# A change to a kernel

A Trainium2 kernel in raw Bass. Each change is traced through the code before it is run; then its result is given, and at the end why.

## The inputs

From the reference program:

~~~python
D_MODEL = 1024
BATCH = 1
SEQ = 512
DEPTH = 1
DEC_BATCH = 8
DEC_SEQ = 16
PAST_LEN = 512
CHUNK = 64
N_PREV_CHUNKS = 8
BAND = (N_PREV_CHUNKS + 1) * CHUNK
SSM_WIDTH = D_MODEL // 2
SSM_GROUP = 16
SSM_GROUPS = SSM_WIDTH // SSM_GROUP
SSM_STATE = 64
ATT_WIDTH = D_MODEL - SSM_WIDTH
ATT_HEAD_DIM = 64
ATT_HEADS = ATT_WIDTH // ATT_HEAD_DIM
REL_CLIP = 128
N_MEM = 256
MEM_HEADS = 4
MEM_HEAD_DIM = D_MODEL // MEM_HEADS
N_GROUPS = 4
EXPERTS_PER_GROUP = 8
N_EXPERTS = N_GROUPS * EXPERTS_PER_GROUP
TOP_K = 2
D_FF_EXPERT = D_MODEL // 4
EPS = 1e-6
F32 = jnp.float32
NEG_INF = -1e30
kernel_name = 'hymba_s5_chunkband_hmoe_stream_step'
~~~

The reference program's inputs, by name, type and shape:

~~~text
x_prompt: float32 [1, 512, 1024]
x_sample: float32 [8, 16, 1024]
mem_prompt: float32 [1, 256, 1024]
cache_attn_k: float32 [1, 8, 512, 8, 64]
cache_attn_v: float32 [1, 8, 512, 8, 64]
state_ssm_re: float32 [1, 8, 32, 64]
state_ssm_im: float32 [1, 8, 32, 64]
cache_mem_k: float32 [1, 8, 256, 4, 256]
cache_mem_v: float32 [1, 8, 256, 4, 256]
norm_mix: float32 [1, 1024]
w_in: float32 [1, 1024, 2048]
ssm_lambda_re: float32 [1, 32, 64]
ssm_lambda_im: float32 [1, 32, 64]
ssm_log_step: float32 [1, 32]
ssm_b_re: float32 [1, 32, 64, 16]
ssm_b_im: float32 [1, 32, 64, 16]
ssm_c_re: float32 [1, 32, 16, 64]
ssm_c_im: float32 [1, 32, 16, 64]
ssm_d: float32 [1, 512]
w_glu: float32 [1, 512, 1024]
att_q_gain: float32 [1, 64]
att_k_gain: float32 [1, 64]
att_rel_bias: float32 [1, 8, 257]
out_norm_ssm: float32 [1, 512]
out_norm_att: float32 [1, 512]
w_out: float32 [1, 1024, 1024]
norm_mem: float32 [1, 1024]
mem_in_norm: float32 [1, 1024]
w_mem_q: float32 [1, 1024, 1024]
w_mem_k: float32 [1, 1024, 1024]
w_mem_v: float32 [1, 1024, 1024]
w_mem_o: float32 [1, 1024, 1024]
mem_q_gain: float32 [1, 256]
mem_k_gain: float32 [1, 256]
norm_ffn: float32 [1, 1024]
router_g_w: float32 [1, 1024, 4]
router_g_b: float32 [1, 4]
router_e_w: float32 [1, 4, 1024, 8]
router_e_b: float32 [1, 4, 8]
exp_w_gate: float32 [1, 32, 1024, 256]
exp_w_up: float32 [1, 32, 1024, 256]
exp_w_down: float32 [1, 32, 256, 1024]
~~~

## The kernel

This version passes the check below. Parts that the changes do not touch are left out, as marked.

~~~python
from contextlib import ExitStack
import numpy as np
import concourse.bass as bass
from concourse import mybir
F32 = mybir.dt.float32
U32 = mybir.dt.uint32
I32 = mybir.dt.int32
ALU = mybir.AluOpType
ACT = mybir.ActivationFunctionType
AXX = mybir.AxisListType.X
P = 128
D = 1024
KT = D // P
TP, TS = 512, 128
NT = (TP + TS) // P
T = NT * P
NB, SQ = 8, 16
HD, NH = 64, 8
AW = NH * HD
NPAIR = NH // 2
CH = 64
REL = 128
G, GC, GS = 32, 16, 64
GP = G // 2
L = 8
NCH = T // L
PCH = TP // L
HALVES = 2
HP = GP // HALVES
NM, MH, MD = 256, 4, 256
NG, EPG = 4, 8
NE = NG * EPG
FF = 256
EPS = 1e-6
NEG = -1e30
CAP = 104
NBLK = -(-T // CAP)
NOV = (2 * T) // CAP - 1
NU = NE + NOV
TWO_PI_HI = 6.28125
TWO_PI_LO = 0.0019353071795864769
GELU_C = 0.7978845608028654
ROUND = 12582912.0
PROMPT_UNITS = [(t, h) for t in range(NT - 1) for h in range(NH)]
MEM_UNITS = [(t, h) for t in range(NT - 1) for h in range(MH)]
BAND_UNITS = len(PROMPT_UNITS) + NB
FILL = [[[], [("v", 3), ("v", 4), ("mk", 0), ("mk", 1)], []],
        [[("mk", 2), ("mk", 3)], [("mv", 0), ("mv", 1), ("mv", 2)], [("mv", 3)]]]
def pe_order():
    o = [("u", t) for t in range(NT)]
    for i in range(10):
        o.append(("qk", i))
        if i >= 2:
            o.append(("qkT", i - 2))
    o += [("v", 0), ("qkT", 8), ("v", 1), ("qkT", 9), ("v", 2)]
    o += [("UT", i) for i in range(8)]
    for hf in range(HALVES):
        o += [("G", 4 * hf + i) for i in range(4)]
        o += FILL[hf][0]
        o += [("K", 4 * hf + i) for i in range(4)]
        o += [("V", 4 * hf + i) for i in range(4)]
        o += FILL[hf][1]
        o += [("Y", 4 * hf + i) for i in range(4)]
        o += [("YT", 4 * hf + i) for i in range(4)]
        o += FILL[hf][2]
    for c in range(4):
        o += [("gg", c), ("gv", c)]
    o += [("S", 0), ("S", 1)]
    o += [("gs", c) for c in range(4)]
    n = len(PROMPT_UNITS)
    for i in range(n + 4):
        if 2 <= i < n:
            o.append(("S", i))
        if 0 <= i - 2 < n:
            o.append(("PT", i - 2))
        if i >= 4 and (i - 4) % 2 == 1 and i - 4 < n:
            o.append(("PV", (i - 4) // 2))
    for b in range(NB + 3):
        if b < NB:
            o += [("sA", b), ("sB", b)]
        if 0 <= b - 1 < NB:
            o += [("sPa", b - 1), ("sPb", b - 1)]
        if 0 <= b - 2 < NB:
            o.append(("sPV", b - 2))
        if 0 <= b - 3 < NB:
            o.append(("sO", b - 3))
    for t in range(NT + 1):
        if t < NT:
            for c in range(2):
                o += [("oS", 2 * t + c), ("oA", 2 * t + c)]
        if t == 0:
            o.append(("ss", 0))
        if t >= 1:
            o += [("x1T", 2 * t - 2), ("x1T", 2 * t - 1)]
    o += [("mkT", i) for i in range(4)]
    for i in range(12):
        if i < 10:
            o.append(("mq", i))
        if i >= 2:
            o.append(("mqT", i - 2))
    n = len(MEM_UNITS)
    for i in range(n + 3):
        if i < n:
            o.append(("mS", i))
        if 0 <= i - 2 < n:
            o.append(("mPT", i - 2))
        if 0 <= i - 3 < n:
            o.append(("mPV", i - 3))
    for i in range(7):
        if i < 4:
            o.append(("mS", n + i))
        if 0 <= i - 1 < 4:
            o.append(("mPT", n + i - 1))
        if 0 <= i - 2 < 4:
            o += [("smPV", 2 * (i - 2)), ("smPV", 2 * (i - 2) + 1)]
        if 0 <= i - 3 < 4:
            o += [("smT", 2 * (i - 3)), ("smT", 2 * (i - 3) + 1)]
    for t in range(NT + 3):
        if t < NT:
            o += [("mo", 2 * t), ("mo", 2 * t + 1)]
        if 0 <= t - 1 < NT:
            o += [("x2T", 2 * t - 2), ("x2T", 2 * t - 1)]
        if 0 <= t - 2 < NT:
            o.append(("rt", t - 2))
        if t >= 3:
            o.append(("rtT", t - 3))
    o += [("rank", 0), ("tab", 0)]
    return o
ORDER = pe_order()
NUMBER = {key: n for n, key in enumerate(ORDER)}
KINDS = sorted({k for k, _ in ORDER})
W_SLOT = {0: 0, 1: 1, 2: 2, 3: 0, 5: 2, 6: 0, 7: 2, 8: 0, 4: 2, 9: 1, 10: 0, 11: 2, 12: 1, 13: 0, 14: 2}
W_LOADS = list(W_SLOT)
W_AFTER = {3: ("u", 4), 5: None, 6: ("v", 4), 7: ("mk", 1), 8: ("mk", 3), 4: ("mv", 1), 9: ("mv", 3), 10: ("mv", 3),
           11: ("ss", 0), 12: ("oA", 8), 13: ("oA", 9), 14: ("mq", 8)}
def w_count(u):
    before = W_LOADS[:W_LOADS.index(u) + 1]
    return sum(W_SLOT[i] == W_SLOT[u] for i in before)
HT = 12288
QT = HT + KT * T
KTO = QT + NPAIR * T
VR = KTO + NPAIR * T
CONST = VR + NT * AW
R = CONST + 2560
WORDS = R + 25472
def program(nc, x_t, x_rows, mem_t, mem_rows, dense_w, exp_gu, exp_dn, ck_t, cv, cmk_t, cmv, cols, k_gain, mk_gain,
            router_w, router_b, ssm_small, ssm_bc, ssm_d, ssm_s0, rel_rev,
            y_out, k_out, v_out, mk_out, mv_out, s_out):
    ctx = ExitStack()
    with ctx:
        arena = ctx.enter_context(nc.sbuf_tensor("arena", [P, WORDS], F32))
        banks = ctx.enter_context(nc.psum_tensor("banks", [P, 8, 512], F32))
        slot_idx = ctx.enter_context(nc.sbuf_tensor("slot_idx", [P, 2 * NT], U32))
        tok_idx = ctx.enter_context(nc.sbuf_tensor("tok_idx", [P, NU], U32))
        ov_regs = ctx.enter_context(nc.sbuf_tensor("ov_regs", [P, NOV + 1], I32))
        u_dram = nc.dram_tensor("u_scratch", [T, 512], F32)
        e_dram = nc.dram_tensor("bias_scratch", [NH, P, 385], F32)
        mk_dram = nc.dram_tensor("memory_key_scratch", [NM, D], F32)
        xn_dram = nc.dram_tensor("xn_scratch", [T, D], F32)
        moe_dram = nc.dram_tensor("moe_scratch", [NU * CAP, D], F32)
        def at(off, *dims, p0=0, p1=P):
            n = int(np.prod(dims))
            v = arena[p0:p1, off:off + n]
            if len(dims) == 1:
                return v
            names = "abcd"[:len(dims)]
            s = " ".join(names)
            return v.rearrange(f"p ({s}) -> p {s}", **{k: d for k, d in zip(names, dims)})
        def sem(name):
            return ctx.enter_context(nc.semaphore(name))
        def spread(ap, shape):
            return ap.to_broadcast(shape)
        W = [at(4096 * s, 4096) for s in range(3)]
        def wdense(u):
            return W[W_SLOT[u]]
        hT = at(HT, KT, T)
        qT = at(QT, NPAIR, T)
        kT = at(KTO, NPAIR, T)
        v_rows = at(VR, NT, AW)
        pos = [CONST]
        def const(*dims):
            off = pos[0]
            pos[0] += int(np.prod(dims))
            assert pos[0] <= R
            return at(off, *dims)
        ident = const(P)
        tri = const(P)
        ones = const(P)
        colc = const(56)
        norm_mix, norm_mem, mem_in_norm, norm_ffn = (colc[:, 8 * i:8 * i + 8] for i in range(4))
        out_ssm, out_att = colc[:, 32:36], colc[:, 36:40]
        q_gain, mq_gain = colc[:, 40:41], colc[:, 41:43]
        bias_far = colc[:, 43:44]
        mq_gain4 = colc[:, 44:48]
        minus_half = const(48)
        kg = const(HD)
        mkg = const(MD)
        rw = const(KT, NG + NE)
        rb = const(NG + NE)
        bias_s = const(144)
        bias_new = const(240)
        ssx, rstd_x = const(NT), const(NT)
        ssm_, rstd_m = const(2), const(2)
        ss1, rstd_1 = const(NT), const(NT)
        ss2, rstd_2 = const(NT), const(NT)
        ssg, rstd_g = const(2 * NT), const(2 * NT)
        iota_slot = const(max(CAP, NU))
        iota32, iota4 = iota_slot[:, 0:NE], iota_slot[:, 0:NG]
# ... lines 209 to 219 left out
        U = at(R + 2560, G, L * GC, p1=NCH)
        Yh = at(R + 2560, L, 256, p1=NCH)
        Gm = at(R + 4608, HP, 2, P)
        UT = at(R + 6656, G, NCH)
        BL = [at(R + 9216 + 1024 * i, HP, L, GC) for i in range(2)]
# ... lines 225 to 235 left out
        def small(*dims, **k):
            off = spos[0]
            spos[0] += int(np.prod(dims))
            assert spos[0] <= R + 23424
            return at(off, *dims, **k)
# ... lines 241 to 265 left out
        PT = [at(HT + 1920 + 640 * i, 5, P) for i in range(4)]
# ... lines 267 to 281 left out
        def mem_loads(b):
            return (NB // 2 if b % 4 < 2 else 0) + b // 4 + 1
# ... lines 284 to 287 left out
        def rt(*dims):
            off = rpos[0]
            rpos[0] += int(np.prod(dims))
            assert rpos[0] <= R + 15616
            return at(off, *dims)
# ... lines 293 to 315 left out
        S = {n: sem(n) for n in names}
        def bank(key):
            return banks[:, NUMBER[key] % 8, :]
        def claim(pe, key):
            n = NUMBER[key]
            if n >= 8:
                kind, i = ORDER[n - 8]
                pe.wait_ge(drained[kind], i + 1)
            return banks[:, n % 8, :]
        def done(eng, key):
            eng.wait_ge(product_ready, NUMBER[key] + 1)
        logit = rt(NT, NG + NE)
        chosen, before = rt(NT + 1, NE), rt(NT + 1, NE)
# ... lines 329 to 350 left out
        def late(i, c, n):
            return not isinstance(i, int) or 4 * i + c >= n
        def wo_rows(wo, k, c):
            return wo[c][:, k, :]
        def ssm_scalar(act, link):
            A = nc.scalar.activation
            act.wait_ge(S["ssm_landed"], 64)
            A(sm[0], par[:, 2, :], ACT.Exp).then_inc(act_ssm, 1)
            act.wait_ge(dve_ssm, 1)
            A(sm[3], sm[1], ACT.Exp).then_inc(act_ssm, 1)
            A(sm[6], sm[1], ACT.Exp, scale=float(L)).then_inc(act_ssm, 1)
            A(sm[4], sm[2], ACT.Sin).then_inc(act_ssm, 1)
            A(sm[5], sm[2], ACT.Sin, scale=0.5).then_inc(act_ssm, 1)
        act_ssm, dve_ssm = sem("ssm_functions"), sem("ssm_arguments")
        def moe_load_first(sp, e):
            if e == 0:
                done(sp, ("smT", NB - 1))
                sp.wait_ge(S["mk_stored"], 16)
            if e == 2:
                done(sp, ("mo", 9))
                sp.wait_ge(S["xn_stored0"], 48)
                sp.wait_ge(S["xn_stored1"], 32)
            sp.dma_start(gu_buf[e], exp_gu[e]).then_inc(moe[f"gu_l{e}"], 16)
            sp.dma_start(dn_buf[e], exp_dn[e]).then_inc(moe[f"dn_l{e}"], 16)
        def moe_sync(sp):
            def step(i, c):
                s = 4 * i + c
                if c >= 1:
                    e = (c + 3) % 4
                    sp.wait_ge(moe["gu_done"], s)
                    sp.dma_start(gu_buf[e], exp_gu[bass.ds(s + 3, 1)].rearrange("e p k n -> (e p) k n")).then_inc(moe[f"gu_l{e}"], 16)
                    sp.wait_ge(moe["dn_done"], 2 * s)
                    sp.dma_start(dn_buf[e], exp_dn[bass.ds(s + 3, 1)].rearrange("e p k n -> (e p) k n")).then_inc(moe[f"dn_l{e}"], 16)
                    store(i, c)
            def store(i, c):
                s = 4 * i + c
                sp.wait_ge(moe["ye_ready"], 2 * s)
                sp.dma_start(moe_dram.ap()[bass.ds((s - 1) * CAP, CAP), :], ye[(c - 1) % 2][0:CAP, :]).then_inc(moe[f"y_st{(c - 1) % 2}"], 16)
# ... lines 389 to 403 left out
        def unit_turn(ps, src, xi):
            for a in range(4):
                last = nc.tensor.transpose(ps[:, a * P:a * P + CAP], src[0:CAP, (4 * xi + a) * P:(4 * xi + a + 1) * P], ident[0:CAP, 0:CAP])
            return last
        def unit_gate_up(ps, x, w):
            for f in range(4):
                for k in range(KT):
                    last = nc.tensor.matmul(ps[:, f * P:f * P + CAP], w[:, k, f * P:(f + 1) * P], x[:, k, 0:CAP],
                                            start=(k == 0), stop=(k == KT - 1))
            return last
        def unit_down(ps, hb, w, c):
            for k in range(2):
                last = nc.tensor.matmul(ps[0:CAP, :], hb[:, k, 0:CAP], w[:, k, c * 512:(c + 1) * 512], start=(k == 0), stop=(k == 1))
            return last
        def moe_tensor(pe):
            def TX(i, c):
                e = 4 * i + c
                pe.wait_ge(moe[f"xg{c % 2}"], 32 * i + 16 * (c // 2 + 1))
                for xi in range(2):
                    if late(i, c, 2):
                        pe.wait_ge(moe["xgT_ready"], 2 * e - 3 + xi)
                    unit_turn(banks[:, 2 * (c % 2) + xi, :], xg[c % 2], xi).then_inc(moe["tx_done"], 1)
            def GU(i, c):
                e = 4 * i + c
                pe.wait_ge(moe["xgT_ready"], 2 * e + 2)
                pe.wait_ge(moe[f"gu_l{c % 4}"], 16 * i + 16 * (c // 4 + 1))
                if late(i, c, 2):
                    pe.wait_ge(moe["h_ready"], e - 1)
                unit_gate_up(banks[:, 4 + c % 2, :], xgT[c % 2], gu_buf[c % 4]).then_inc(moe["gu_done"], 1)
            def DN(i, c):
                e = 4 * i + c
                pe.wait_ge(moe["h_ready"], e + 1)
                pe.wait_ge(moe[f"dn_l{c % 4}"], 16 * i + 16 * (c // 4 + 1))
                for ch in range(2):
                    if late(i, c, 1):
                        pe.wait_ge(moe["ye_ready"], 2 * e - 1 + ch)
                    unit_down(banks[:, 6 + ch, :], h_b[c % 2], dn_buf[c % 4], ch).then_inc(moe["dn_done"], 1)
# ... lines 441 to 477 left out
            def load_w(u):
                if W_AFTER.get(u):
                    done(sp, W_AFTER[u])
                sp.dma_start(wdense(u), dense_w[u]).then_inc(w_landed[W_SLOT[u]], 16)
# ... lines 482 to 537 left out
            def load_keys(b):
                if b >= 2:
                    done(sp, ("sB", b - 2))
                elif b == 0:
                    sp.wait_ge(S["s_stored"], 16)
                    sp.wait_ge(S["k_stored0"], 32)
                    sp.wait_ge(S["k_stored1"], 48)
                    sp.wait_ge(drained["gs"], 4)
                sp.dma_start(kc[b % 2], ck_t[b]).then_inc(S[f"kc{b % 2}"], 16)
            def load_values(b):
                if b >= 2:
                    done(sp, ("sPV", b - 2))
                sp.dma_start(vc[b % 2], cv[b].rearrange("(t p) d -> p t d", p=P)).then_inc(S[f"vc{b % 2}"], 16)
# ... lines 551 to 562 left out
            def load_mem_keys(b):
                if b >= 4:
                    done(sp, ("mS", len(MEM_UNITS) + (b - 4) // 2))
                elif b >= 2:
                    done(sp, ("mq", 9))
                elif b == 1:
                    sp.wait_ge(S["mk_stored"], 16)
                    done(sp, ("mkT", 3))
                sp.dma_start(mkc[b % 4], cmk_t[b]).then_inc(S[f"kc{b % 4}"], 16)
            def load_mem_values(b):
                if b >= 4:
                    done(sp, ("smPV", 2 * (b // 2 - 2) + 1))
                elif b == 3:
                    done(sp, ("mS", len(MEM_UNITS) - 1))
                elif b == 2:
                    done(sp, ("mPV", len(MEM_UNITS) - 1))
                elif b == 1:
                    done(sp, ("mqT", 9))
                else:
                    done(sp, ("sPV", NB - 1))
                sp.dma_start(mvc[b % 4], cmv[b].rearrange("(t p) d -> p t d", p=P)).then_inc(S[f"vc{b % 4}"], 16)
# ... lines 584 to 603 left out
        def _(pe):
            def dense(key, lhs, rhs, n, k=KT):
                ps = claim(pe, key)
                for i in range(k):
                    last = nc.tensor.matmul(ps[:, 0:n], lhs(i), rhs(i), start=(i == 0), stop=(i == k - 1))
                last.then_inc(product_ready, 1)
            def w_at(u, first=True):
                if first:
                    pe.wait_ge(w_landed[W_SLOT[u]], 16 * w_count(u))
                return wdense(u).rearrange("p (k n) -> p k n", k=KT)
            def tok(t):
                return slice(t * P, (t + 1) * P)
            def qkT(i):
                ps = claim(pe, ("qkT", i)).rearrange("p (a b) -> p a b", a=4)
                pe.wait_ge(S["qk_normed"], i + 1)
                for a in range(NPAIR):
                    last = nc.tensor.transpose(ps[:, a, :], nrm[i % 2][:, a * P:(a + 1) * P], ident)
                last.then_inc(product_ready, 1)
# ... lines 622 to 639 left out
            def v_product(t):
                w = w_at(3, t == 0)
                dense(("v", t), lambda k: hT[:, k, tok(t)], lambda k: w[:, k, :], 512)
            def mem_product(kind, i):
                w = w_at((5 if kind == "mk" else 7) + i // 2, i % 2 == 0)
                if kind == "mk" and i == 0:
                    pe.wait_ge(S["memT_ready"], 1)
                dense((kind, i), lambda k: memT[:, k, tok(i % 2)], lambda k: w[:, k, :], 512)
            def fill(products):
                for kind, i in products:
                    if kind == "v":
                        v_product(i)
                    else:
                        mem_product(kind, i)
# ... lines 654 to 664 left out
            for hf in range(HALVES):
                pe.wait_ge(S["b_ready"], hf + 1)
                for i in range(4):
# ... lines 668 to 671 left out
                    last.then_inc(product_ready, 1)
                fill(FILL[hf][0])
                pe.wait_ge(S["w_ready"], hf + 1)
                for i in range(4):
# ... lines 676 to 686 left out
                for i in range(4):
# ... lines 688 to 695 left out
                    last.then_inc(product_ready, 1)
                fill(FILL[hf][1])
                pe.wait_ge(S["state_ready"], hf + 1)
                for i in range(4):
# ... lines 700 to 713 left out
                for i in range(4):
# ... lines 715 to 718 left out
                    last.then_inc(product_ready, 1)
                fill(FILL[hf][2])
            wg = w_at(4).rearrange("p k n -> p (k n)").rearrange("p (k n) -> p k n", k=4)
            pe.wait_ge(S["gelu_ready"], 2)
# ... lines 723 to 727 left out
            def scores(i):
                t, h = PROMPT_UNITS[i]
                ps = claim(pe, ("S", i))
                lo = HD * (h % 2)
                nc.tensor.matmul(ps[:, 0:P * (t + 1)], qT[lo:lo + HD, h // 2, tok(t)], kT[lo:lo + HD, h // 2, 0:P * (t + 1)],
                                 start=True, stop=True).then_inc(product_ready, 1)
# ... lines 734 to 742 left out
            def turn(kind, i, unit, tiles, first=0):
                ps = claim(pe, (kind, i)).rearrange("p (a b) -> p a b", a=4)
                pe.wait_ge(S["p_scaled"], unit + 1)
                for a in range(tiles):
                    last = nc.tensor.transpose(ps[:, a, :], Pb[unit % 3][:, (first + a) * P:(first + a + 1) * P], ident)
                last.then_inc(product_ready, 1)
# ... lines 749 to 795 left out
            def turn_rows(kind, i):
                t, hh = i // 2, i % 2
                ps = claim(pe, (kind, i)).rearrange("p (a b) -> p a b", a=4)
                for a in range(4):
                    last = nc.tensor.transpose(ps[:, a, :], xr[:, t, (4 * hh + a) * P:(4 * hh + a + 1) * P], ident)
                last.then_inc(product_ready, 1)
# ... lines 802 to 842 left out
            def mem_turn(i):
                ps = claim(pe, ("mPT", i)).rearrange("p (a b) -> p a b", a=4)
                pe.wait_ge(S["p_scaled"], BAND_UNITS + i + 1)
                for a in range(2):
                    last = nc.tensor.transpose(ps[:, a, :], mP[i % 4][:, a * P:(a + 1) * P], ident)
                last.then_inc(product_ready, 1)
# ... lines 849 to 876 left out
                    mem_turn(n + i - 1)
                if 0 <= i - 2 < 4:
                    pe.wait_ge(drained["mPT"], n + i - 1)
                    for c in range(2):
                        ps = claim(pe, ("smPV", 2 * (i - 2) + c))
                        for b2 in range(2):
                            b = 2 * (i - 2) + b2
                            pe.wait_ge(S[f"vc{b % 4}"], 16 * mem_loads(b))
                            for k in range(2):
                                last = nc.tensor.matmul(ps[64 * b2:64 * b2 + 64, :], mPT[(n + i - 2) % 4][:, k, 64 * b2:64 * b2 + 64],
                                                        mvc[b % 4][:, k, 512 * c:512 * c + 512], start=(k == 0), stop=(k == 1))
                        last.then_inc(product_ready, 1)
                if 0 <= i - 3 < 4:
                    for c in range(2):
                        j = 2 * (i - 3) + c
                        ps = claim(pe, ("smT", j)).rearrange("p (a b) -> p a b", a=4)
                        pe.wait_ge(drained["smPV"], j + 1)
                        for a in range(4):
                            last = nc.tensor.transpose(ps[:, a, :], sm_rows[(i - 3) % 2][:, (4 * c + a) * P:(4 * c + a + 1) * P], ident)
                        last.then_inc(product_ready, 1)
            wo2 = [w_at(13), w_at(14)]
            pe.wait_ge(drained["mPV"], n)
            pe.wait_ge(drained["smT"], NB)
            for t in range(NT + 3):
                if t < NT:
                    for c in range(2):
                        dense(("mo", 2 * t + c), lambda k: oT[:, k, tok(t)], lambda k: wo2[c][:, k, :], 512)
                if 0 <= t - 1 < NT:
                    for hh in range(2):
                        pe.wait_ge(drained["mo"], 2 * t - 1 + hh)
                        turn_rows("x2T", 2 * t - 2 + hh)
                if 0 <= t - 2 < NT:
                    ps = claim(pe, ("rt", t - 2))
                    pe.wait_ge(drained["x2T"], 2 * (t - 1))
                    for k in range(KT):
                        last = nc.tensor.matmul(ps[0:NG + NE, 0:P], rw[:, k, :], hT[:, k, tok(t - 2)], start=(k == 0), stop=(k == KT - 1))
                    last.then_inc(product_ready, 1)
                if t >= 3:
                    ps = claim(pe, ("rtT", t - 3))
                    pe.wait_ge(drained["rt"], t - 2)
                    nc.tensor.transpose(ps[:, 0:NG + NE], logit_t[(t - 3) % 2][0:NG + NE, :], ident[0:NG + NE, 0:NG + NE]).then_inc(product_ready, 1)
            pe.wait_ge(S["choice_ready"], 1)
            ps = claim(pe, ("rank", 0))
            n = (NT + 1) * NE
            nc.tensor.matmul(ps[:, 0:n], tri, chosen.rearrange("p t e -> p (t e)"), start=True, stop=False)
            nc.tensor.matmul(ps[:, 0:n], ones, before.rearrange("p t e -> p (t e)"), start=False, stop=True).then_inc(product_ready, 1)
            ps = claim(pe, ("tab", 0))
            pe.wait_ge(S["table_parts_ready"], 1)
            for j in range(2):
                for t in range(NT):
                    last = nc.tensor.matmul(ps[0:CAP, 0:NU], slot_hot[:, j, t, :], unit_tok[:, j, t, :],
                                            start=(j == t == 0), stop=(j == 1 and t == NT - 1))
            last.then_inc(product_ready, 1)
            moe_tensor(pe)
        @block.scalar
        def _(act):
            n_chain = [0]
            def link(ins):
                n_chain[0] += 1
                ins.then_inc(act_chain, 1)
                act.wait_ge(act_chain, n_chain[0])
            A = nc.scalar.activation
            act.wait_ge(S["x_landed"], 16)
            for t in range(NT):
                if t:
                    act.wait_ge(S["x_squared"], t)
                A(squares, x_early[:, t, :], ACT.Square, accum_out=ssx[:, t:t + 1]).then_inc(S["x_squared"], 1)
            ssm_scalar(act, link)
            act.wait_ge(S["rstd_x_ready"], 1)
            for t in range(NT):
                done(act, ("u", t))
                if t >= 2:
                    act.wait_ge(S[f"u_stored{t % 2}"], 16 * (t // 2))
                A(raw[t % 2], bank(("u", t)), ACT.Copy, scale=rstd_x[:, t:t + 1]).then_inc(drained["u"], 1)
            act.wait_ge(S["mem_landed"], 16)
            for t in range(2):
                act.wait_ge(*((S["mem_squared"], t) if t else (S["x_squared"], NT)))
                A(squares, mem_r[:, t, :], ACT.Square, accum_out=ssm_[:, t:t + 1]).then_inc(S["mem_squared"], 1)
            act.wait_ge(S["u_stored0"], 48)
            act.wait_ge(S["u_stored1"], 32)
            def qkT(i):
                done(act, ("qkT", i))
                src = bank(("qkT", i)).rearrange("p (a b) -> p a b", a=4)
                dst = (qT if i < 5 else kT)[:, :, (i % 5) * P:(i % 5 + 1) * P]
                if i < 5:
                    A(dst, src, ACT.Copy, scale=tmp48[:, 0:1]).then_inc(drained["qkT"], 1)
                else:
                    A(dst, src, ACT.Copy).then_inc(drained["qkT"], 1)
            act.wait_ge(S["hT_ready"], 3)
            for i in range(10):
                done(act, ("qk", i))
                if i >= 2:
                    act.wait_ge(S["qk_normed"], i - 1)
                A(raw[i % 2], bank(("qk", i)), ACT.Copy, scale=rstd_x[:, i % 5:i % 5 + 1]).then_inc(drained["qk"], 1)
                if i >= 2:
                    qkT(i - 2)
            def v_out_rows(t):
                done(act, ("v", t))
                A(v_rows[:, t, :], bank(("v", t)), ACT.Copy, scale=rstd_x[:, t:t + 1]).then_inc(drained["v"], 1)
            def mem_rows_out(kind, i):
                n = i if kind == "mk" else 4 + i
                done(act, (kind, i))
                if n == 0:
                    act.wait_ge(S["rstd_m_ready"], 1)
                if n >= 2:
                    act.wait_ge(S[f"m_stored{n % 2}"], 16 * (n // 2))
                A(m_stage[n % 2], bank((kind, i)), ACT.Copy, scale=rstd_m[:, i % 2:i % 2 + 1]).then_inc(drained[kind], 1)
            def fill(products):
                for kind, i in products:
                    if kind == "v":
                        v_out_rows(i)
                    else:
                        mem_rows_out(kind, i)
            for t in range(3):
                v_out_rows(t)
                if t < 2:
                    qkT(8 + t)
            act.wait_ge(S["U_landed"], 16)
            A(U.rearrange("p g (j c) -> p j g c", j=L), Uc.rearrange("p j (g c) -> p j g c", g=G), ACT.Copy).then_inc(S["U_turned"], 1)
            for i in range(8):
                done(act, ("UT", i))
                A(UT[:, 4 * i:4 * i + 4, :], bank(("UT", i)).rearrange("p (a b) -> p a b", a=4)[:, :, 0:NCH], ACT.Copy).then_inc(drained["UT"], 1)
            done(act, ("UT", 7))
            def gelu_square(hf):
                act.wait_ge(drained["YT"], 4 * hf + 4)
                A(gelu_sq[hf], y_half[hf], ACT.Square).then_inc(S["gelu_sq"], 1)
            def gelu_tanh(hf):
                act.wait_ge(S["gelu_arg"], hf + 1)
                A(gelu_sq[hf], gelu_sq[hf], ACT.Tanh, scale=GELU_C).then_inc(S["gelu_th"], 1)
            for hf in range(HALVES):
                for i in range(4):
                    done(act, ("G", 4 * hf + i))
                    if hf:
                        done(act, ("V", 3))
                    A(Gm[:, 2 * i:2 * i + 2, :, :].rearrange("p a r b -> p (a r b)"), bank(("G", 4 * hf + i)), ACT.Copy).then_inc(drained["G"], 1)
                fill(FILL[hf][0])
                for i in range(4):
                    done(act, ("V", 4 * hf + i))
                    dst = (Vr, Vi)[i % 2][:, 4 * (i // 2):4 * (i // 2) + 4, :].rearrange("p a b -> p (a b)")
                    act.wait_ge(S["w_ready"], hf + 1)
                    A(dst, bank(("V", 4 * hf + i))[:, 0:4 * NCH], ACT.Copy).then_inc(drained["V"], 1)
                fill(FILL[hf][1])
                if hf:
                    act.wait_ge(S["state_ready"], 2)
                    gelu_square(0)
                for i in range(4):
                    if hf and i == 2:
                        gelu_tanh(0)
                    done(act, ("Y", 4 * hf + i))
                    if hf:
                        done(act, ("YT", 3))
                    g2, q = i % 2, i // 2
                    dst = Yh.rearrange("p j (a g c) -> p a g j c", g=2, c=GC)[:, 4 * q:4 * q + 4, g2, :, :]
                    src = bank(("Y", 4 * hf + i)).rearrange("p (a j c) -> p a j c", a=4, c=GC)[0:NCH]
                    A(dst, src, ACT.Copy).then_inc(drained["Y"], 1)
                for i in range(4):
                    done(act, ("YT", 4 * hf + i))
                    src = bank(("YT", 4 * hf + i)).rearrange("p (a b) -> p a b", a=4)[:, :, 0:NCH]
                    dst = yT[:, 2 * hf + i // 2, :].rearrange("p (c j) -> p j c", j=L)[:, 4 * (i % 2):4 * (i % 2) + 4, :]
                    A(dst, src, ACT.Copy).then_inc(drained["YT"], 1)
            act.wait_ge(drained["YT"], 8)
            gelu_square(1)
            gelu_tanh(1)
            fill(FILL[1][2])
            act.wait_ge(S["gelu_ready"], 2)
            for c in range(4):
                done(act, ("gg", c))
                if c >= 2:
                    act.wait_ge(drained["gv"], c - 1)
                A(glu_t[c % 2], bank(("gg", c)), ACT.Tanh, scale=0.25).then_inc(drained["gg"], 1)
            def exp_unit(i, parts):
                act.wait_ge(S["row_max"], i + 1)
                if i >= 3:
                    turned(act, i - 3)
                for j, (key, n, c0) in enumerate(parts):
                    ins = A(Pb[i % 3][:, c0:c0 + n], bank(key)[:, 0:n], ACT.Exp, bias=smax[:, i % 4, 2:3],
                            accum_out=ssum[:, i % 4, j:j + 1])
                    if j < len(parts) - 1:
                        ins.then_inc(drained[key[0]], 1)
                ins.then_inc(drained[parts[-1][0][0]], 1)
            def turned(eng, i):
                n = len(PROMPT_UNITS)
                done(eng, ("PT", i) if i < n else ("sPb", i - n))
            def pt_out(kind, i, unit, tiles, first=0):
                done(act, (kind, i))
                if unit >= 4:
                    n = len(PROMPT_UNITS)
                    u = unit - 4
                    done(act, ("PV", u // 2) if u < n else ("sPV", u - n))
                src = bank((kind, i)).rearrange("p (a b) -> p a b", a=4)[:, 0:tiles, :]
                A(PT[unit % 4][:, first:first + tiles, :], src, ACT.Copy).then_inc(drained[kind], 1)
            def exp_prompt(i):
                exp_unit(i, [(("S", i), P * (PROMPT_UNITS[i][0] + 1), 0)])
            exp_prompt(0)
            exp_prompt(1)
            for c in range(4):
                done(act, ("gs", c))
                act.wait_ge(*((drained["gv"], c + 3) if c < 2 else (drained["gs"], c - 1)))
                A(glu_t[c % 2][:, 0:P], bank(("gs", c))[:, 0:P], ACT.Tanh, scale=0.25).then_inc(S["glu_th"], 1)
            n = len(PROMPT_UNITS)
            for i in range(n + 2):
                if 2 <= i < n:
                    exp_prompt(i)
                if i >= 2:
                    pt_out("PT", i - 2, i - 2, PROMPT_UNITS[i - 2][0] + 1)
            for b in range(NB + 2):
                if b < NB:
                    exp_unit(n + b, [(("sA", b), 512, 0), (("sB", b), P, 512)])
                if 0 <= b - 1 < NB:
                    pt_out("sPa", b - 1, n + b - 1, 4)
                    pt_out("sPb", b - 1, n + b - 1, 1, first=4)
                if b >= 2:
                    done(act, ("sPV", b - 2))
                    if b >= 4:
                        done(act, ("sO", b - 4))
                    A(s_rows[b % 2], bank(("sPV", b - 2))[:, 0:P], ACT.Copy).then_inc(drained["sPV"], 1)
            for t in range(NT):
                act.wait_ge(drained["oA"], 2 * t + 2)
                if t:
                    act.wait_ge(S["x_squared"], NT + t)
                A(at(R + 22528, D), xr[:, t, :], ACT.Square, accum_out=ss1[:, t:t + 1]).then_inc(S["x_squared"], 1)
            for i in range(4):
                done(act, ("mkT", i))
                src = bank(("mkT", i)).rearrange("p (a b) -> p a b", a=4)
                A(mkT[:, 4 * (i % 2):4 * (i % 2) + 4, (i // 2) * P:(i // 2 + 1) * P], src, ACT.Copy).then_inc(drained["mkT"], 1)
            act.wait_ge(S["rstd_1_ready"], 1)
            for i in range(10):
                done(act, ("mq", i))
                if i >= 2:
                    act.wait_ge(S["mq_normed"], i - 1)
                A(mraw[i % 2], bank(("mq", i)), ACT.Copy, scale=rstd_1[:, i // 2:i // 2 + 1]).then_inc(drained["mq"], 1)
            def mem_pt(i):
                done(act, ("mPT", i))
                n = len(MEM_UNITS)
                if i >= 4:
                    j = i - 4
                    done(act, ("mPV", j) if j < n else ("smPV", 2 * (j - n) + 1))
                A(mPT[i % 4], bank(("mPT", i)).rearrange("p (a b) -> p a b", a=4)[:, 0:2, :], ACT.Copy).then_inc(drained["mPT"], 1)
            n = len(MEM_UNITS)
            act.wait_ge(S["x_squared"], NT + NT)
            def mem_exp(i):
                act.wait_ge(S["row_max"], BAND_UNITS + i + 1)
                if i >= 4:
                    done(act, ("mPT", i - 4))
                A(mP[i % 4], bank(("mS", i))[:, 0:NM], ACT.Exp, bias=smax[:, i % 4, 2:3],
                  accum_out=ssum[:, i % 4, 0:1]).then_inc(drained["mS"], 1)
            for i in range(n + 2):
                if i < n:
                    mem_exp(i)
                if i >= 2:
                    mem_pt(i - 2)
            act.wait_ge(S["v_stored"], 16)
            for i in range(6):
                if i < 4:
                    mem_exp(n + i)
                if 0 <= i - 1 < 4:
                    mem_pt(n + i - 1)
                if i >= 2:
                    if i >= 4:
                        done(act, ("smT", 2 * (i - 4) + 1))
                    for c in range(2):
                        done(act, ("smPV", 2 * (i - 2) + c))
                        A(sm_rows[i % 2][:, 512 * c:512 * c + 512], bank(("smPV", 2 * (i - 2) + c)), ACT.Copy).then_inc(drained["smPV"], 1)
            def normed_rows(t):
                act.wait_ge(S["rstd_2_ready"], t + 1)
                if t >= 2:
                    act.wait_ge(S[f"xn_stored{t % 2}"], 16 * (t // 2))
                A(xn[t % 2], xr[:, t, :], ACT.Copy, scale=rstd_2[:, t:t + 1]).then_inc(S["xn_ready"], 1)
            for t in range(NT):
                act.wait_ge(drained["mo"], 2 * t + 2)
                if t:
                    act.wait_ge(S["x_squared"], 2 * NT + t)
                A(at(R + 14592, D), xr[:, t, :], ACT.Square, accum_out=ss2[:, t:t + 1]).then_inc(S["x_squared"], 1)
                if t >= 1:
                    normed_rows(t - 1)
            normed_rows(NT - 1)
            act.wait_ge(S["logits_ready"], 1)
            A(gsm[1], gsm[1], ACT.Exp).then_inc(S["choice_exp"], 1)
            act.wait_ge(S["logits_ready"], 2)
            A(rs_[4], rs_[4], ACT.Exp).then_inc(S["choice_exp"], 1)
            def TH(i, c):
                e = 4 * i + c
                act.wait_ge(moe["gu_done"], e + 1)
                if late(i, c, 2):
                    act.wait_ge(moe["h_ready"], e - 1)
                A(th_b[c % 2][:, :, 0:CAP], banks[:, 4 + c % 2, :].rearrange("p (a b) -> p a b", a=4)[:, 0:2, 0:CAP], ACT.Tanh,
                  scale=0.5).then_inc(moe["th_ready"], 1)
            def YE(i, c):
                e = 4 * i + c
                if late(i, c, 2):
                    act.wait_ge(moe[f"y_st{c % 2}"], 32 * i + 16 * (c // 2))
                for ch in range(2):
                    act.wait_ge(moe["dn_done"], 2 * e + ch + 1)
                    A(ye[c % 2][0:CAP, ch * 512:(ch + 1) * 512], banks[0:CAP, 6 + ch, :], ACT.Copy).then_inc(moe["ye_ready"], 1)
            TH(0, 0)
            for c in range(1, 5):
                TH(0, c)
                YE(0, c - 1)
            with act.Fori(1, 7) as i:
                for c in range(1, 5):
                    TH(i, c)
                    YE(i, c - 1)
            for c in range(29, 32):
                TH(0, c)
                YE(0, c - 1)
            YE(0, 31)
            nov = act.value_load(ov_regs[0:1, NOV:NOV + 1], min_val=0, max_val=NOV)
            act.wait_ge(moe["y_st0"], 16 * 16)
            with act.Fori(0, NOV) as v:
                with act.If(v < nov):
                    act.wait_ge(moe["gu_done"], NE + v + 1)
                    A(th_b[0][:, :, 0:CAP], banks[:, 4, :].rearrange("p (a b) -> p a b", a=4)[:, 0:2, 0:CAP], ACT.Tanh,
                      scale=0.5).then_inc(moe["th_ready"], 1)
                    act.wait_ge(moe["dn_done"], 2 * NE + v + 1)
                    act.wait_ge(moe["y_st0"], 16 * (NE // 2) + 16 * v)
                    A(ye[0][0:CAP, 0:512], banks[0:CAP, 6, :], ACT.Copy)
                    A(ye[0][0:CAP, 512:1024], banks[0:CAP, 7, :], ACT.Copy).then_inc(moe["ye_ready"], 1)
        @block.gpsimd
        def _(pool):
            n_chain = [0]
            g = nc.gpsimd
            def link(ins):
                n_chain[0] += 1
                ins.then_inc(pool_chain, 1)
                pool.wait_ge(pool_chain, n_chain[0])
            def rsqrt_mean(dst, src, n, count, signal, col=8):
                mean = tmp48[:, col:col + n]
                link(g.tensor_scalar(mean, src, 1.0 / count, EPS, ALU.mult, ALU.add))
                g.tensor_tensor(dst, mean, minus_half[:, 0:n], ALU.pow).then_inc(signal, 1)
            link(g.memset(minus_half, -0.5))
            link(g.memset(ident, 0.0))
            link(g.affine_select(out=ident, in_=ident, compare_op=ALU.not_equal, fill=1.0, base=0,
                                 pattern=[[-1, P]], channel_multiplier=1))
            link(g.memset(ones, 1.0))
            link(g.affine_select(out=tri, in_=ones, compare_op=ALU.is_gt, fill=0.0, base=0,
                                 pattern=[[1, P]], channel_multiplier=-1))
            link(g.iota(iota_slot, [[1, max(CAP, NU)]], base=0, channel_multiplier=0, allow_small_or_imprecise_dtypes=True))
# ... lines 1214 to 1223 left out
            def k_store(i):
                pool.wait_ge(S["qk_normed"], i + 1)
                g.dma_start(k_out[(i - 5) * P:(i - 4) * P, :], nrm[i % 2]).then_inc(S[f"k_stored{i % 2}"], 16)
# ... lines 1227 to 1233 left out
            g.dma_start(v_out.rearrange("(t p) d -> p t d", p=P), v_rows).then_inc(S["v_stored"], 16)
            for kind, dst in (("mk", mk_dram.ap()), ("mv", mv_out)):
                for i in range(4):
                    pool.wait_ge(drained[kind], i + 1)
# ... lines 1238 to 1274 left out
            def GA(i, c):
                e = 4 * i + c
                if c >= 2:
                    pool.wait_ge(moe["tx_done"], 2 * e - 2)
                col = tok_idx[0:CAP, bass.ds(e, 1)] if not isinstance(e, int) else tok_idx[0:CAP, e:e + 1]
                g.indirect_dma_start(xg[c % 2][0:CAP, :], None, xn_dram.ap(), bass.IndirectOffsetOnAxis(col, 0)).then_inc(moe[f"xg{c % 2}"], 16)
# ... lines 1281 to 1301 left out
        def _(dve):
            n_chain = [0]
            v = nc.vector
            def link(ins):
                n_chain[0] += 1
                ins.then_inc(dve_chain, 1)
                dve.wait_ge(dve_chain, n_chain[0])
            def tt(o, a, b, op):
                link(v.tensor_tensor(o, a, b, op))
            def cmul(or_, oi, ar, ai, br, bi, x, y, conj_b=False):
                v.tensor_tensor(x, ar, br, ALU.mult)
                tt(y, ai, bi, ALU.mult)
                tt(or_, x, y, ALU.add if conj_b else ALU.subtract)
                v.tensor_tensor(x, ai, br, ALU.mult)
                tt(y, ar, bi, ALU.mult)
                tt(oi, x, y, ALU.subtract if conj_b else ALU.add)
# ... lines 1318 to 1401 left out
            def phases(hf):
                s = slice(HP * hf, HP * hf + HP)
                x, y = wr, wi
                v.tensor_copy(Tr[:, :, 0], e8[0][:, s])
                link(v.tensor_copy(Ti[:, :, 0], e8[1][:, s]))
                n = 1
                while n < PCH:
                    a_, b_ = (spread(q[:, :, n - 1:n], [P, HP, n]) for q in (Tr, Ti))
                    cmul(Tr[:, :, n:2 * n], Ti[:, :, n:2 * n], Tr[:, :, 0:n], Ti[:, :, 0:n], a_, b_, x[:, :, 0:n], y[:, :, 0:n])
                    n *= 2
                link(v.tensor_copy(rho_t, spread(sm[6][:, s].unsqueeze(2), [P, HP, PCH])))
                link(v.memset(rho_t[:, :, 0], 0.0))
# ... lines 1414 to 1428 left out
            def states(hf):
# ... lines 1430 to 1451 left out
                SS = [q[:, :, PCH:NCH].rearrange("p a (b c) -> p a b c", c=2) for q in (Sr, Si)]
                VV = [q[:, :, PCH:NCH].rearrange("p a (b c) -> p a b c", c=2) for q in (Vr, Vi)]
# ... lines 1454 to 1547 left out
            def soft_out(i, kinds, two, signal):
                for kind, c in kinds:
                    dve.wait_ge(drained[kind], c)
                src = ssum[:, i % 4, 0:1]
                if two:
                    tt(src, src, ssum[:, i % 4, 1:2], ALU.add)
                v.reciprocal(ssum[:, i % 4, 3:4], src).then_inc(signal, 1)
            mem = [False]
            n = len(PROMPT_UNITS)
            def attn_in(i):
                if i < n:
                    t, h = PROMPT_UNITS[i]
                    b = bias_p[:, h, :] if t else bias_p[:, h, P:2 * P]
                    soft_in(i, [(("S", i), P * (t + 1), b, P * max(t - 1, 0))], S["row_max"])
                else:
                    b = i - n
                    soft_in(i, [(("sA", b), 512, bias_s[:, 0:P], 384),
                                (("sB", b), P, bias_new[:, 112 - SQ * b:240 - SQ * b], 0)], S["row_max"])
            def attn_out(i):
                if i < n:
                    soft_out(i, [("S", i + 1)], False, S["p_normed"])
                else:
                    soft_out(i, [("sA", i - n + 1), ("sB", i - n + 1)], True, S["p_normed"])
            def pv_out(m):
                t, h = PROMPT_UNITS[2 * m]
                done(dve, ("PV", m))
                v.tensor_copy(yaT[:, h // 2, t * P:(t + 1) * P], bank(("PV", m))[:, 0:P]).then_inc(drained["PV"], 1)
            def spv_out(b):
                done(dve, ("sO", b))
                ps = bank(("sO", b))[:, 0:P].rearrange("p (a s) -> p a s", s=SQ)
                for h2 in range(2):
                    lo = HD * h2
                    ins = v.tensor_copy(yaT[lo:lo + HD, :, TP + SQ * b:TP + SQ * b + SQ], ps[lo:lo + HD, h2:8:2, :])
                ins.then_inc(drained["sO"], 1)
# ... lines 1582 to 1601 left out
            def branch_squares(y, cols, n_sums):
                if n_sums:
                    dve.wait_ge(S["sq_ready"], n_sums)
                tt(branch_sq[:, :, cols], y[:, :, cols], y[:, :, cols], ALU.mult)
            def branch_sums(br, cols):
                v.tensor_reduce(branch_sum[br][:, cols], branch_sq[:, :, cols].rearrange("p k t -> p t k"), AXX, ALU.add
                                ).then_inc(S["sq_ready"], 1)
            def branch_scale(y, gain, cols):
                w = cols.stop - cols.start
                v.tensor_tensor(y[:, :, cols], y[:, :, cols], spread(gain.unsqueeze(2), [P, 4, w]), ALU.mult
                                ).then_inc(S["branch_scaled"], 1)
# ... lines 1613 to 1646 left out
            def turn_out(kind, i, gain):
                t, hh = i // 2, i % 2
                done(dve, (kind, i))
                v.tensor_tensor(hT[:, 4 * hh:4 * hh + 4, t * P:(t + 1) * P], bank((kind, i)).rearrange("p (a b) -> p a b", a=4),
                                spread(gain[:, 4 * hh:4 * hh + 4].unsqueeze(2), [P, 4, P]), ALU.mult).then_inc(drained[kind], 1)
# ... lines 1652 to 1683 left out
            def mqT_out(j):
                done(dve, ("mqT", j))
                v.tensor_tensor(qm[:, 4 * (j % 2):4 * (j % 2) + 4, (j // 2) * P:(j // 2 + 1) * P],
                                bank(("mqT", j)).rearrange("p (a b) -> p a b", a=4),
                                spread(mq_gain4.unsqueeze(2), [P, 4, P]), ALU.mult).then_inc(drained["mqT"], 1)
# ... lines 1689 to 1707 left out
            def mem_out(i):
                soft_out(i, [("mS", i + 1)], False, S["p_normed"])
            def mpv_out(j):
                t, h = MEM_UNITS[j]
                done(dve, ("mPV", j))
                v.tensor_copy(oT[:, 2 * h:2 * h + 2, t * P:(t + 1) * P],
                              bank(("mPV", j)).rearrange("p (a b) -> p a b", a=4)[:, 0:2, :]).then_inc(drained["mPV"], 1)
            def smt_out(i):
                for c in range(2):
                    done(dve, ("smT", 2 * i + c))
                    ps = bank(("smT", 2 * i + c)).rearrange("p (a b h s) -> p a b h s", a=4, b=2, s=SQ)
                    for q in range(2):
                        dst = oT[:, 4 * c + 2 * q:4 * c + 2 * q + 2, TP + 2 * SQ * i:TP + 2 * SQ * (i + 1)]
                        ins = v.tensor_copy(dst.rearrange("p a (b s) -> p a b s", s=SQ), ps[:, 2 * q:2 * q + 2, :, 2 * c + q, :])
                    ins.then_inc(drained["smT"], 1)
            def mem_in(i):
                if i >= 4:
                    dve.wait_ge(S["p_scaled"], BAND_UNITS + i - 3)
                soft_in(i, [(("mS", i), NM, None, 0)], S["row_max"])
# ... lines 1727 to 1778 left out
            def first(mask, idx, iota, n, shape, onehot, scratch):
                link(v.scalar_tensor_tensor(scratch, mask, -64.0, spread(iota.unsqueeze(1), shape), ALU.mult, ALU.add))
                link(v.tensor_reduce(idx, scratch, AXX, ALU.min))
                link(v.tensor_scalar(idx, idx, 64.0, None, ALU.add))
                tt(onehot, spread(iota.unsqueeze(1), shape), spread(idx.unsqueeze(2), shape), ALU.is_equal)
# ... lines 1784 to 1851 left out
            def xg_out(src, dst, xi):
                return v.tensor_tensor(dst[:, 4 * xi:4 * xi + 4, 0:CAP], src.rearrange("p (a b) -> p a b", a=4)[:, :, 0:CAP],
                                       spread(norm_ffn[:, 4 * xi:4 * xi + 4].unsqueeze(2), [P, 4, CAP]), ALU.mult)
            def gated(ps, th, hb, a_done):
                b4 = ps.rearrange("p (a b) -> p a b", a=4)
                v.scalar_tensor_tensor(a_b[:, :, 0:CAP], th[:, :, 0:CAP], 1.0, b4[:, 0:2, 0:CAP], ALU.add, ALU.mult).then_inc(moe_a, 1)
                dve.wait_ge(moe_a, a_done)
                return v.scalar_tensor_tensor(hb[:, :, 0:CAP], a_b[:, :, 0:CAP], 0.5, b4[:, 2:4, 0:CAP], ALU.mult, ALU.mult)
            def XT(i, c):
                e = 4 * i + c
                if late(i, c, 2):
                    dve.wait_ge(moe["gu_done"], e - 1)
                for xi in range(2):
                    dve.wait_ge(moe["tx_done"], 2 * e + xi + 1)
                    xg_out(banks[:, 2 * (c % 2) + xi, :], xgT[c % 2], xi).then_inc(moe["xgT_ready"], 1)
            def H(i, c):
                e = 4 * i + c
                dve.wait_ge(moe["th_ready"], e + 1)
                if late(i, c, 2):
                    dve.wait_ge(moe["dn_done"], 2 * e - 2)
                if late(i, c, 1):
                    dve.wait_ge(moe["h_ready"], e)
                gated(banks[:, 4 + c % 2, :], th_b[c % 2], h_b[c % 2], e + 1).then_inc(moe["h_ready"], 1)
# ... lines 1875 to 1903 left out
_INS = ["x_t", "x_rows", "mem_t", "mem_rows", "dense_w", "exp_gu", "exp_dn", "ck_t", "cv", "cmk_t", "cmv", "cols", "k_gain",
        "mk_gain", "router_w", "router_b", "ssm_small", "ssm_bc", "ssm_d", "ssm_s0", "rel_rev"]
_OUTS = [("y", (T, D)), ("k", (T, AW)), ("v", (T, AW)), ("mk", (NM, D)), ("mv", (NM, D)), ("s", (P, 2, GP, NB + 1))]
def kernel(**inputs):
# ... lines 1908 to 1910 left out
    def tiles(a, n):
        return a.reshape(-1, P, n).transpose(1, 0, 2)
    def col(a):
        return a.reshape(-1, P).T
# ... lines 1915 to 1955 left out
    for name in _INS:
        a = np.ascontiguousarray(arrays[name])
        sent[f"in_{name}"] = a
        ins[name] = nc.dram_tensor(f"in_{name}", a.shape, mybir.dt.from_np(a.dtype), kind="ExternalInput").ap()
    for name, shape in _OUTS:
        outs[f"{name}_out"] = nc.dram_tensor(f"out_{name}", shape, F32, kind="ExternalOutput").ap()
    program(nc, **ins, **outs)
    got = run_bass_kernel_spmd(nc, [sent], core_ids=[0]).results[0]
    y, k, v, mk, mv, s = (np.asarray(got[f"out_{name}"]) for name, _ in _OUTS)
    s = s.reshape(2, GS, 2, GP, NB + 1).transpose(2, 4, 3, 0, 1).reshape(2, NB + 1, G, GS)
    heads = lambda a, *lead: a.reshape(*lead, NH, HD)
    return (y[:TP].reshape(1, TP, D), y[TP:].reshape(NB, SQ, D),
            heads(k[:TP], 1, 1, TP), heads(v[:TP], 1, 1, TP), s[0, 0:1][None], s[1, 0:1][None],
            mk.reshape(1, 1, NM, MH, MD), mv.reshape(1, 1, NM, MH, MD),
            heads(k[TP:], 1, NB, SQ), heads(v[TP:], 1, NB, SQ), s[0, 1:][None], s[1, 1:][None])
~~~

## The check

Each version is built for the chip and then run in the instruction-level simulator with its race detector on. The run must end, and the outputs must be finite and agree with the reference within bounds. A version can fail by a data race, a semaphore race, a deadlock, NaN or inf, wrong values, a read of memory that it has not written, or a refusal by the build. The simulator fills memory that was never written with NaN and refuses most reads of bytes that still belong to an earlier tile.

## Change 1, to the kernel above

~~~diff
--- before.py
+++ after.py
@@ -44,8 +44,8 @@
 PROMPT_UNITS = [(t, h) for t in range(NT - 1) for h in range(NH)]
 MEM_UNITS = [(t, h) for t in range(NT - 1) for h in range(MH)]
 BAND_UNITS = len(PROMPT_UNITS) + NB
-FILL = [[[], [("v", 3), ("v", 4), ("mk", 0), ("mk", 1)], []],
-        [[("mk", 2), ("mk", 3)], [("mv", 0), ("mv", 1), ("mv", 2)], [("mv", 3)]]]
+FILL = [[[], [("v", 3), ("v", 4), ("mk", 0)], [("mk", 1)]],
+        [[("mk", 2), ("mk", 3)], [("mv", 0), ("mv", 1)], [("mv", 2), ("mv", 3)]]]
 def pe_order():
     o = [("u", t) for t in range(NT)]
     for i in range(10):
~~~

### Trace

1. The diff has one hunk with two lines of `FILL`. For half 0, `("mk", 1)` moves from list 1 to list 2, which was empty before. For half 1, `("mv", 2)` moves from list 1 to list 2, ahead of `("mv", 3)`. Touched: the positions in `ORDER`, hence banks `NUMBER % 8`; the semaphores `product_ready`, `drained["mk"]`, `drained["mv"]`, `m_stored0/1`; and the buffers `m_stage[0/1]`. No shape changes.

2. Does the TensorE stream follow the new `ORDER`? `pe_order` adds `o += FILL[hf][2]` after the four YT of each half. The TensorE block has `fill(FILL[hf][2])` inside `for hf in range(HALVES)`, after its YT loop. So mk1 is issued after YT3 and before G4, and mv2, mv3 come after YT7. `product_ready` numbers and issue order agree, which closes that for TensorE.

3. Are the weights still right? mk0 and mk1 use load 5, mk2 and mk3 load 6, mv0 and mv1 load 7, mv2 and mv3 load 8. `w_at` waits when `i % 2 == 0`, and the first product of each pair still precedes the second. Load 7 goes to slot 2 after `("mk", 1)`, the last reader of load 5. Load 8 goes to slot 0 after `("mk", 3)`. Load 4 goes to slot 2 after `("mv", 1)`. The `done` on these keys uses the new `NUMBER`, so each overwrite still waits for its last reader. How the load calls are interleaved on the sync engine is left out.

4. Does ScalarE drain every product? Its half loop contains `fill(FILL[hf][0])`, then the V copies, `fill(FILL[hf][1])`, the Y copies and the YT copies. The body ends with `A(dst, src, ACT.Copy).then_inc(drained["YT"], 1)`; no third fill stands in it. After the loop come `gelu_square(1)`, `gelu_tanh(1)` and `fill(FILL[1][2])`, for half 1 only. `FILL[0][2]` was empty before, so its absence cost nothing. Now it holds `("mk", 1)`, and ScalarE never calls `mem_rows_out("mk", 1)`.

5. The counts by hand: ScalarE runs mk0 (half 0, list 1), mk2 and mk3 (half 1, list 0). Each adds 1 to `drained["mk"]`, so its highest value is 3, where four products need 4. Could another printed line raise it? The increment is `then_inc(drained[kind], 1)` in `mem_rows_out`, and that is the place that drains this kind.

6. TensorE in half 1: after mk1 the order is G4, G5, G6, G7, mk2, mk3, K4, K5, K6, K7, V4, V5, V6, V7. K5 stands eight after mk1 and waits `drained["mk"] >= 2`, which the copy of mk2 meets. K4 stands eight after YT3, whose drain is of another kind. V6 is seven after mk3, and V7 is eight after it, so `claim` gives `pe.wait_ge(drained["mk"], 4)`. The value stays 3, so TensorE stops at V7.

7. ScalarE then: G4 to G7 need TensorE only up to G7. mk2 has n = 2 and waits `m_stored0 >= 16`, given by the store of mk0. mk3 has n = 3 and waits `m_stored1 >= 16`. Does that arrive? The gpsimd loop with i = 1 waits `drained["mk"] >= 2`, met after mk2, and a store follows in lines left out; the buffer parity suggests `m_stage[1]`. If it comes, mk3 passes and the value reaches 3. ScalarE next does `done(act, ("V", 4 * hf + i))` up to V7, which TensorE never issues. If it does not come, ScalarE stops sooner. Either way a wait lasts for ever.

8. Independently, gpsimd with i = 3 waits `drained["mk"] >= 4` in `pool.wait_ge(drained[kind], i + 1)`, also never met.

9. Can another fault be reported earlier? The store for i = 1 would take `m_stage[1]` though no copy of mk1 wrote it. Whether those bytes hold older arena data or were never written depends on the placement, which is left out. The readers of the key scratch lie past the stop. K5 overwrites mk1's bank, which nobody read, in TensorE's own program order; the Trainium skill's PSUM page states that matmuls complete in program order, so no race arises there.

10. Half 1's mv moves: ScalarE's lists 1 and 2 of half 1 are both called, so mv0 to mv3 would each be drained. That part closes.

11. Weighing: the missing ScalarE drain of mk1 starves a count that TensorE at V7 and gpsimd both wait on, on every schedule. The stale `m_stage[1]` read is possible but depends on unseen placement. The forecast is a hang.

Verdict before the run: it deadlocks (chance of passing: 2 in 100).

### Result

The version deadlocked.

~~~text
DeadlockException: Deadlock detected!
simulate(): machine quiescent with 47 timeline(s) still parked — deadlock:
  core 0 I-1045: parked on SemWait { wait: SyncWait { sync_type: semaphore, id: 116, ant_name: Some("drained_mk"), wait_mode: sem_ge_imm, wait_value: Some(4), wait_reg: None }, receive_overhead_ns: 29 }
  core 0 I-171: parked on SemWait { wait: SyncWait { sync_type: semaphore, id: 100, ant_name: Some("product_ready"), wait_mode: sem_ge_imm, wait_value: Some(76), wait_reg: None }, receive_overhead_ns: 0 }
  core 0 I-3933: parked on SemWait { wait: SyncWait { sync_type: semaphore, id: 100, ant_name: Some("product_ready"), wait_mode: sem_ge_imm, wait_value: Some(74), wait_reg: None }, receive_overhead_ns: 4 }
  core 0 I-4771: parked on SemWait { wait: SyncWait { sync_type: semaphore, id: 116, ant_name: Some("drained_mk"), wait_mode: sem_ge_imm, wait_value: Some(4), wait_reg: None }, receive_overhead_ns: 8 }
[cut]
~~~

## Trying a fix

Steps 4 to 7 found it: `drained_mk` stops at 3 while TensorE at V7 waits for 4 (I-1045), and ScalarE waits for V7's `product_ready` 74 (I-3933); step 8 gives I-4771. The list is cut. ScalarE must drain `FILL[0][2]` after half 0's YT copies.

~~~diff
--- before.py
+++ after.py
@@ -1035,4 +1035,6 @@
                     dst = yT[:, 2 * hf + i // 2, :].rearrange("p (c j) -> p j c", j=L)[:, 4 * (i % 2):4 * (i % 2) + 4, :]
                     A(dst, src, ACT.Copy).then_inc(drained["YT"], 1)
+                if not hf:
+                    fill(FILL[0][2])
             act.wait_ge(drained["YT"], 8)
             gelu_square(1)
~~~

mk1 is copied before G4, in TensorE's order, so `drained["mk"]` reaches 4 for V7 and gpsimd's last key store. mk1 has n = 1 and needs no earlier store. Half 1's mv2 and mv3 stay drained by the existing call after GELU, so nothing is copied twice. The remaining risk is a left-out reader or a buffer overlap that depends on mk1's former place; mk3 already uses the same stage later, which makes that unlikely. Chance of passing: 90 in 100.

The patched version passed the check.

The pass confirms that the missing drain was the fault. The patch cures it and keeps both moves of the change, mk1's and mv2's; it was not run on a chip. The copy need not follow half 0's YT copies directly: TensorE first needs that drain at K5, so the copy could also stand after the G4 to G7 copies. The forecast guessed at left-out readers and placement. No other printed list lacks its drain.

## Why change 1 failed

The deciding rule comes from the code: each product in `ORDER` needs one drain, called by the engine that owns it, since `claim` counts drains by kind. Before the change mk1 stood in `FILL[0][1]`, which ScalarE calls in half 0, and the uncalled `FILL[0][2]` was empty. A chip would hang too, by the code's counts (not run).

The trace in hindsight. The forecast was right, and by the real cause. Step 4 decided it, with steps 5 and 6 giving the count and the stop at V7.

The result all but settles step 7's doubt. V6 (72) shares mk2's bank, so TensorE passes a wait for `drained["mk"] >= 3` before V7's wait, and ScalarE was parked at V7. So mk3's copy ran, and its `m_stored1` wait was met, likely by a store of the uncopied `m_stage[1]`. That store, and step 9's placement of the buffer, rest on left-out lines; no refusal of that read stands in the printed part of the message. In the patched version ScalarE copies mk1 into that buffer and only then raises `drained["mk"]` to 2, for which the store waits. Step 10 holds as well: the patched version keeps mv2 in `FILL[1][2]` and passed.

To carry over. When a product moves to another fill list of a schedule that several engines replay, check that each engine calls that list in that half, above all a list that was empty before; then count the drains against the later `claim` and store waits.
